# A change to a kernel

A Trainium2 kernel in Tile for eight cores. Each change is traced through the code before it is run; then its result is given, and at the end why.

## The inputs

From the reference program:

~~~python
D_MODEL = 1024
BATCH = 1
SEQ = 512
DEPTH = 2
RET_HEADS = 8
RET_DK = 64
RET_DV = 128
RET_CHUNK = 128
RET_THETA = 10000.0
DSA_HEADS = 8
DSA_DIM = 64
ROT_DIM = DSA_DIM // 4
ROPE_THETA = 500000.0
IDX_HEADS = 4
IDX_DIM = 64
TOPK_MAX = 256
Q_BLOCK = 128
RWKV_HEADS = 8
RWKV_DIM = 64
DECAY_LORA = 64
AAA_LORA = 64
GATE_LORA = 128
RWKV_GN_EPS = 64e-5
D_FF = 2816
RMS_EPS = 1e-6
NEG_INF = -1e30
N_BRANCH = 3
RET_WIDTH = RET_HEADS * RET_DV
DSA_WIDTH = DSA_HEADS * DSA_DIM
RWKV_WIDTH = RWKV_HEADS * RWKV_DIM
RET_SIZES = (RET_HEADS * RET_DK, RET_HEADS * RET_DK, RET_HEADS * RET_DV, RET_HEADS * RET_DV)
DSA_SIZES = (DSA_HEADS * DSA_DIM, DSA_DIM, DSA_DIM, IDX_HEADS * IDX_DIM, IDX_DIM, IDX_HEADS)
RWKV_SIZES = (RWKV_WIDTH, RWKV_WIDTH, RWKV_WIDTH, DECAY_LORA, AAA_LORA, GATE_LORA)
GATE_COLS = N_BRANCH * D_MODEL
GROUP_SIZES = (sum(RET_SIZES), sum(DSA_SIZES), sum(RWKV_SIZES), GATE_COLS)
N_IN = sum(GROUP_SIZES)
~~~

The reference program's inputs, by name, type and shape, before any split over the cores:

~~~text
x: bfloat16 [1, 512, 1024]
norm_ffa: bfloat16 [2, 1024]
ffa_w_in: bfloat16 [2, 1024, 5632]
ffa_w_out: bfloat16 [2, 2816, 1024]
norm_mix: bfloat16 [2, 1024]
w_in: bfloat16 [2, 1024, 8900]
rwkv_mu: bfloat16 [2, 1792]
rwkv_w0: bfloat16 [2, 512]
rwkv_w2: bfloat16 [2, 64, 512]
rwkv_a0: bfloat16 [2, 512]
rwkv_a2: bfloat16 [2, 64, 512]
rwkv_g2: bfloat16 [2, 128, 512]
rwkv_k_k: bfloat16 [2, 512]
rwkv_k_a: bfloat16 [2, 512]
rwkv_r_k: bfloat16 [2, 8, 64]
rwkv_ln_w: bfloat16 [2, 512]
rwkv_ln_b: bfloat16 [2, 512]
p_ret: bfloat16 [2, 1024, 1024]
p_dsa: bfloat16 [2, 512, 1024]
p_rwkv: bfloat16 [2, 512, 1024]
w_out: bfloat16 [2, 1024, 1024]
norm_ffb: bfloat16 [2, 1024]
ffb_w_in: bfloat16 [2, 1024, 5632]
ffb_w_out: bfloat16 [2, 2816, 1024]
norm_final: bfloat16 [1024]
~~~

## The kernel

This version passes the check below. Parts that the changes do not touch are left out, as marked.

~~~python
import numpy as np
import ml_dtypes
import concourse.bass as bass
from concourse import mybir
from concourse.kernels.custom_comms.mesh import tile_mesh_einops_device
BF = mybir.dt.bfloat16
F32 = mybir.dt.float32
AF = mybir.ActivationFunctionType
OP = mybir.AluOpType
AX = mybir.AxisListType
W8 = ("core_a", "core_b", "hbm")
G8 = [list(range(8))]
T, D, L = 512, 1024, 2
FS = 352
HT = 256
EPS = 1e-6
NEG = -1e30
BIG = float(np.float32(ml_dtypes.bfloat16(1e30)))
C_RQ, C_RK, C_RV, C_RG = 0, 64, 128, 256
C_R, C_K, C_WA, C_G, C_V, C_DV = 384, 448, 512, 640, 768, 832
C_DK, C_KI, C_GATE, C_DQ, C_QI, C_W = 896, 960, 1024, 1408, 1920, 2176
NCOL = 2180
# ... lines 23 to 33 left out
def _tables():
    bf = ml_dtypes.bfloat16
    t = {}
    eye = np.eye(128, dtype=np.float32)
# ... lines 38 to 45 left out
    C = np.concatenate([rc.T, rc.T], 0)
    S = np.concatenate([-rs.T, rs.T], 0)
    t["ropeC"] = np.concatenate([C, C * 0.125], 0).astype(bf)
    t["ropeS"] = np.concatenate([S, S * 0.125], 0).astype(bf)
    perm = np.zeros((128, 128), np.float32)
# ... lines 51 to 55 left out
    C = np.ones((64, T))
    S = np.zeros((64, T))
# ... lines 58 to 63 left out
    perm = np.zeros((128, 128), np.float32)
    for m in range(128):
        d = m % 64
        if d < 16:
            perm[m - d + (d + 8) % 16, m] = 1
    t["permD"] = perm.astype(bf)
    own = np.array([[(j // 32) * 256 + 32 * c + j % 32 for j in range(64)] for c in range(8)])
# ... lines 71 to 77 stand in the diff
    t["decay"] = np.stack([np.where(rel >= 0, np.exp(lg[c] * np.maximum(rel, 0)), 0.0) for c in range(8)]).astype(np.float32)
    i = np.arange(128)
    lo = (i[None, :] < i[:, None]).astype(np.float32)
    t["mA"] = lo.astype(bf)
    t["mE"] = np.concatenate([lo.T, (i[:, None] <= i[None, :]).astype(np.float32)], 1).astype(bf)
    lv = []
    for l in range(7):
        b = 1 << l
# ... lines 86 to 92 stand in the diff
    nc = tc.nc
    V, A, PE, P, SP = nc.vector, nc.scalar, nc.tensor, nc.gpsimd, nc.sync
# ... lines 95 to 97 left out
    tabs = {k: nc.inline_tensor(v, name="tb_" + k) for k, v in _tables().items()}
    probe = globals().get("_probe")
# ... lines 100 to 109 left out
    with const as cp, wts as wp, act as ap, one as op_, psA as pa, psB as pb:
        def mmt(shape=(128, 2, HT), dt=F32):
            return pa.tile(list(shape), dt, name="mm", tag="mm")
        def hdt(shape, dt=F32):
            return pb.tile(list(shape), dt, name="hd", tag="hd")
        xin = cp.tile([128, 4, 128], BF, name="xin")
        SP.dma_start(out=xin[:], in_=ins["x"][0, :, :].rearrange("(a p) d -> p a d", p=128))
        ct = {}
# ... lines 118 to 129 left out
        ident = ct["identb"]
        W = {}
# ... lines 132 to 157 left out
            g2 = wp.tile([128, 64], BF, name="g2", tag="g2")
# ... lines 159 to 176 left out
            wm = wp.tile([128, 8, NCOL], BF, name="wm", tag="wm", bufs=1)
# ... lines 178 to 202 left out
            pd = wp.tile([128, 4, 128], BF, name="pd", tag="pd", bufs=1)
# ... lines 204 to 212 left out
        identf = ct["identf"]
        load_ffn(0, "a")
        load_small(1)
# ... lines 216 to 222 stand in the diff
        ctab("cscore", BF, True)
# ... lines 224 to 230 left out
        onesb = cp.tile([128, 1], BF, name="onesb")
# ... lines 232 to 240 left out
        xr = [cp.tile([128, HT], F32, name=f"xr{h}") for h in range(2)]
# ... lines 242 to 252 left out
        def send_a(h, g):
            m = ap.tile([128, HT + 6], BF, name="msg", tag=f"msg{h}")
            P.memset(m[:, 0:2], 0.0)
            sq = ap.tile([128, HT], BF, name="sq", tag=f"sq{h}")
            A.activation(sq[:], xr[h][:], AF.Square)
            A.activation(m[:, 2 : HT + 2], xr[h][:], AF.Copy, scale=g)
            return m, sq
        def send_b(h, msq):
            m, sq = msq
            ps = hdt([128, 2])
            for j in range(2):
                PE.matmul(ps[:, j : j + 1], sq[:, 128 * j : 128 * j + 128], onesb[:], start=True, stop=True)
            V.tensor_copy(m[:, HT + 2 : HT + 4], ps[:])
            V.tensor_tensor(out=m[:, HT + 4 : HT + 6], in0=ps[:], in1=m[:, HT + 2 : HT + 4], op=OP.subtract)
            xg = ap.tile([128, 8, HT + 6], BF, name="xg", tag=f"xg{h}")
            gather(xg[:], m[:], "R p f -> S p R f", f"h{h}")
            return xg
        def send_x(h, g):
            return send_b(h, send_a(h, g))
        def stat_a(xg, h):
            ss = ap.tile([128, 2], F32, name="ss", tag=f"ss{h}")
            V.tensor_reduce(out=ss[:], in_=xg[:, :, HT + 2 : HT + 6].rearrange("p r (q t) -> p t r q", q=2), axis=AX.XY, op=OP.add)
            rt = ap.tile([128, 2], F32, name="rt", tag=f"rt{h}")
            rsq(rt[:], ss[:], 2, 1.0 / D, EPS)
            return rt
        def stat_b(rt, h):
            ps = hdt([128, HT])
            for j in range(2):
                PE.matmul(ps[:, 128 * j : 128 * j + 128], rt[:, j : j + 1].to_broadcast([128, 128]), identf[:], start=True, stop=True)
            rb = ap.tile([128, HT], F32, name="rb", tag=f"rb{h}")
            A.activation(rb[:], ps[:], AF.Copy)
            return rb
        def stat(xg, h):
            return stat_b(stat_a(xg, h), h)
        class Ffn:
            def __init__(self, l, s, h):
                self.wi, self.wo, self.h = W["ffi", l, s], W["ffo", l, s], h
                self.xg, self.acts, self.ps = xs[h], [], {}
# ... lines 291 to 299 left out
                g = ap.tile([128, HT], F32, name="fg", tag="fg", bufs=2)
# ... lines 301 to 303 left out
                u = ap.tile([128, HT], F32, name="fu", tag="fu", bufs=2)
# ... lines 305 to 325 left out
            def sum(self):
                h = self.h
                ps = hdt([128, HT])
                for r in range(8):
                    PE.matmul(ps[:], ident[:], self.rcv[:, r, :], start=(r == 0), stop=(r == 7))
# ... lines 331 to 337 stand in the diff
                    rt0 = stat_a(f0.xg, 0)
# ... lines 339 to 341 left out
                    if pend:
                        pend[0].sum()
                        msq = send_a(1, pend[1])
# ... lines 345 to 369 left out
                    if gn is not None:
                        msq = send_a(0, gn)
                    f1.ev(2)
                    f1.out(0)
                    if gn is not None:
                        xs[0] = send_b(0, msq)
                    for b in range(1, 4):
# ... lines 377 to 386 stand in the diff
            om = op_.tile([128, 14], F32, name="om", tag="om")
            V.tensor_scalar(out=om[:], in0=pf[:], scalar1=-1.0, scalar2=1.0, op0=OP.mult, op1=OP.add)
# ... lines 389 to 391 left out
            V.tensor_scalar(out=ka1[:], in0=pf[:, 10:11], scalar1=-0.5, scalar2=1.0, op0=OP.mult, op1=OP.add)
# ... lines 393 to 404 stand in the diff
                    V.tensor_copy(xo[:, :, 64 * d + 32 * h : 64 * d + 32 * h + 32], xg[:, :, bass.ds(pidv * 32 + 2, 32)])
            def projF(c0, h, prev=0):
                ps = mmt((128, HT + prev))
                for k in range(8):
                    PE.matmul(ps[:], wm[:, k, c0 : c0 + 128], xgs[h][:, k, 2 - prev : HT + 2], start=(k == 0), stop=(k == 7))
                return ps
            kT = op_.tile([65, T], BF, name="kT", tag="kT")
            kiT = op_.tile([128, T], BF, name="kiT", tag="kiT")
# ... lines 413 to 415 left out
            P.memset(kT[64:65, :], 1.0)
# ... lines 417 to 425 stand in the diff
                V.tensor_tensor(out=t1[:], in0=k0[:], in1=C[:, sl(h)], op=OP.mult)
                t2 = ap.tile([128, HT], BF, name="dk2", tag="dk2")
                V.tensor_tensor(out=t2[:], in0=p2[:], in1=S[:, sl(h)], op=OP.mult)
# ... lines 429 to 435 stand in the diff
                return tmp
            def shift_b(dst, ps, tmp, mucol, a, b):
                V.scalar_tensor_tensor(out=dst, in0=ps[a:b, 0:HT], scalar=pf[a:b, mucol : mucol + 1], in1=tmp[a:b, :], op0=OP.mult, op1=OP.add)
# ... lines 439 to 446 left out
            eL = op_.tile([64, T], F32, name="eL", tag="eL")
# ... lines 448 to 452 left out
            WU = op_.tile([128, 4, 128], BF, name="WU", tag="WU")
            QcT = op_.tile([64, 4, 64], F32, name="QcT", tag="QcT")
            Nc = op_.tile([64, 4, 64], F32, name="Nc", tag="Nc")
            Rt = op_.tile([64, T], BF, name="Rt", tag="Rt")
            yw = [None, None]
            def rwkv_a(h):
                s = sl(h)
                ps = projF(C_WA, h, 1)
                wa = ap.tile([128, HT], BF, name="wa", tag="wa")
# ... lines 462 to 473 stand in the diff
                kn = ap.tile([128, 2], F32, name="kn", tag="kn")
# ... lines 475 to 480 left out
                tw = ap.tile([64, HT], F32, name="tw", tag="tw")
                A.activation(tw[:], pl[:], AF.Tanh, bias=hf[0:64, 7:8], scale=0.5)
                ta = ap.tile([64, HT], F32, name="ta", tag="ta")
# ... lines 484 to 490 stand in the diff
                enL = ap.tile([64, HT], F32, name="enL", tag="enL")
                A.activation(enL[:], Lc[:], AF.Exp, scale=-1.0)
# ... lines 493 to 498 stand in the diff
                kk = ap.tile([64, HT], F32, name="kk", tag="kk")
# ... lines 500 to 502 left out
                kh = ap.tile([64, HT], F32, name="kh", tag="kh")
# ... lines 504 to 511 left out
            def rwkv_v(h):
                s = sl(h)
                ps = projF(C_V, h, 1)
# ... lines 515 to 520 stand in the diff
                A.activation(vT[:, 2 * h : 2 * h + 2, :], pt2[:, :, 0:64], AF.Copy)
                A.activation(vd[:, 2 * h : 2 * h + 2, 0:64], pt2[:, :, 64:128], AF.Copy)
            def rwkv_g(h):
                s = sl(h)
                ps = projF(C_G, h, 1)
                gl = ap.tile([128, HT], BF, name="gl", tag="gl")
                tmp = shift_a(ps, 5, 128)
# ... lines 528 to 533 stand in the diff
                pbn = hdt([64, HT])
                PE.matmul(pbn[:], rkm[:], rk_[:, s], start=True, stop=True)
                V.tensor_tensor(out=bon[:, s], in0=pbn[:], in1=vv[0:64, s], op=OP.mult)
# ... lines 537 to 539 left out
            def rwkv_b1(h):
                cs_ = (2 * h, 2 * h + 1)
                p1 = hdt([128, 2, 256])
# ... lines 543 to 549 left out
                mE = ct["mE"][:].unsqueeze(1).to_broadcast([128, 2, 256])
                V.tensor_tensor(out=e1, in0=p1[:], in1=mE, op=OP.mult)
                X = ap.tile([128, 2, 2, 128], BF, name="X", tag=f"X{h}", bufs=2)
                V.tensor_tensor(out=X[:, 0, :, :], in0=p3[:], in1=ct["mL0"][:].unsqueeze(1).to_broadcast([128, 2, 128]), op=OP.mult)
                P.tensor_tensor(out=X[:, 0, :, :], in0=X[:, 0, :, :], in1=idb, op=OP.add)
# ... lines 555 to 564 stand in the diff
                for j, c in enumerate(cs_):
                    ar = AR[:, c, :, :].rearrange("p a t -> p (a t)")
# ... lines 567 to 572 stand in the diff
                    PE.transpose(pt[:, j, 1, :], Kh[:, ch(c)], ident[0:64, 0:64])
                    PE.transpose(pt[:, j, 2, :], AR[:, c, 0, :], ident[0:64, 0:64])
# ... lines 575 to 580 left out
            def inv_p(h, lv):
                X, AT = Xs[h], ATs[h]
                pp1 = hdt([128, 2, 128])
                for j in range(2):
                    PE.matmul(pp1[:, j, :], AT[:, lv, j, :], X[:, 0, j, :], start=True, stop=True)
                P1 = ap.tile([128, 2, 128], BF, name="P1", tag=f"P1{h}", bufs=2)
                A.activation(P1[:], pp1[:], AF.Copy)
                return P1
# ... lines 589 to 602 stand in the diff
                X = Xs[h]
# ... lines 604 to 610 stand in the diff
                    PE.matmul(pq[:, 1, j, :], BKT[:, c, 0, :], WU[:, c, 64:128], start=True, stop=False)
                    PE.matmul(pq[:, 1, j, :], BKT[:, c, 1, :], vT[:, c, :], start=False, stop=True)
                V.tensor_tensor(out=QcT[:, 2 * h : 2 * h + 2, :], in0=pq[:, 0, :, :], in1=identf[0:64, 0:64].unsqueeze(1).to_broadcast([64, 2, 64]), op=OP.add)
                for j, c in enumerate(cs_):
                    A.activation(Nc[:, c, :], pq[:, 1, j, :], AF.Copy, scale=eL[:, 128 * c + 127 : 128 * c + 128])
                prt = hdt([64, 2, 128])
# ... lines 617 to 635 stand in the diff
                for j, c in enumerate((2 * h, 2 * h + 1)):
# ... lines 637 to 639 left out
                    if c > 0:
# ... lines 641 to 658 stand in the diff
                V.tensor_tensor(out=yc[:], in0=yc[:], in1=pk[:], op=OP.mult)
                V.scalar_tensor_tensor(out=yc[:], in0=yc[:], scalar=pf[0:64, 13:14], in1=bon[:, s], op0=OP.add, op1=OP.add)
# ... lines 661 to 665 left out
            qr = op_.tile([64, T], BF, name="qr", tag="qr")
            kr = op_.tile([64, T], BF, name="kr", tag="kr")
            vr = op_.tile([128, 4, 128], BF, name="vr", tag="vr")
# ... lines 669 to 712 stand in the diff
            gth = op_.tile([128, 3, T], BF, name="gth", tag="gth")
            def gates(h):
# ... lines 715 to 725 stand in the diff
                for k in range(8):
# ... lines 727 to 732 stand in the diff
                A.activation(QP[:, :, 0, :], psq[0:64, 0:256].rearrange("p (j d) -> p j d", d=64), AF.Copy)
                A.activation(QA[:, 8:12, :], psq[0:64, 256:512].rearrange("p (j d) -> p j d", d=64), AF.Copy)
# ... lines 735 to 746 left out
# ... lines 747 to 752 stand in the diff
                for j in range(4):
                    PE.transpose(pst[0:64, 4 + j, :], QA[:, 8 + j, :], ident[0:64, 0:64])
                qiT = op_.tile([128, 4, 64], BF, name="qiT", tag="qiT")
# ... lines 756 to 761 stand in the diff
                            PE.matmul(ps[64 * kh : 64 * kh + 64, q, :], qiT[64:128, 2 * hp + q, :], kiT[64:128, HT * kh : HT * kh + HT], start=True, stop=True)
                    rl = ap.tile([128, 2, HT], F32, name="rl", tag="rl")
                    A.activation(rl[:], ps[:], AF.Relu)
# ... lines 765 to 814 stand in the diff
                        PE.matmul(pav[:, a, :], pT[:, c, 128 * a : 128 * a + 128], vd[:, c, :], start=(c == 0), stop=(c == 3))
                rec = op_.tile([128, 4, 1], F32, name="rec", tag="rec")
# ... lines 817 to 822 stand in the diff
                ydm = op_.tile([128, 4, 2, 32], BF, name="ydm", tag="ydm")
                V.tensor_copy(ydm[0:64, :, :, :].rearrange("p a h t -> p a (h t)"), pyt[:, :, 0:64])
# ... lines 825 to 885 stand in the diff
            V.tensor_copy(gv[:], W["pv", l][:, 0:3])
            gvs.append(gv)
# ... lines 888 to 902 stand in the diff
            A.activation(xb[:], xr[h][:], AF.Copy, scale=gff[:])
# ... lines 904 to 914 left out
            fg = ap.tile([128, 8, 2, 130], BF, name="xg", tag=f"xg{h}")
# ... lines 916 to 929 left out
~~~

## The check

Each version is built for the chip and then run in the instruction-level simulator with its race detector on. The run must end, and the outputs must be finite and agree with the reference within bounds. A version can fail by a data race, a semaphore race, a deadlock, NaN or inf, wrong values, a read of memory that it has not written, or a refusal by the build. The simulator fills memory that was never written with NaN and refuses most reads of bytes that still belong to an earlier tile. Tile gives a tile its slot at its first write; tiles of one tag take their slots in the order in which the code first writes them, while other ready work may be reordered; a deadlock over slots is found when the kernel is built.

## Change 1, to the kernel above

~~~diff
--- before.py
+++ after.py
@@ -71,7 +71,8 @@
     own2 = np.concatenate([own, own], 1)
     t["ownCS"] = np.stack([np.concatenate([dc[own2[c]], ds_[own2[c]]], 1) for c in range(8)]).astype(np.float32)
     cb = np.where(np.arange(T)[None, None, :] <= own[:, :, None], 0.0, NEG)
-    t["cbias"] = np.where(cb == 0, NEG, 2 * NEG).astype(bf)
+    cbi = np.where(cb == 0, NEG, 2 * NEG)
+    t["cbias"] = np.concatenate([cbi[:, :, :256], cbi[:, :, 256:]], 1).astype(bf)
     t["cscore"] = np.concatenate([cb[:, :, :256], cb[:, :, 256:]], 1).astype(bf)
     lg = np.log1p(-(2.0 ** (-5.0 - np.arange(8))))
     rel = np.arange(T)[None, :] - np.arange(128)[:, None]
@@ -86,7 +87,8 @@
         lv.append(((i[:, None] // (2 * b) == i[None, :] // (2 * b)) & ((i[:, None] // b) % 2 == 1) & ((i[None, :] // b) % 2 == 0)).astype(np.float32))
     t["mL0"] = lv[0].astype(bf)
     t["mLT"] = np.concatenate([m.T for m in lv], 1).astype(bf)
-    t["i64r"] = np.tile(np.eye(64), (1, 8)).astype(bf)
+    e8 = np.tile(np.eye(64), (1, 8))
+    t["i64z"] = np.concatenate([np.concatenate([e8, 0 * e8], 0), np.concatenate([0 * e8, e8], 0)], 1).astype(bf)
     t["cent"] = (np.eye(64) - 1.0 / 64).astype(bf)
     return t
 def kernel(tc, ins, outs):
@@ -216,7 +218,7 @@
         gfin = cp.tile([128, 1], BF, name="gfin")
         SP.dma_start(out=gfin[:], in_=ins["norm_final"][:].unsqueeze(1))
         load_vecs(0)
-        for k in ("dsaC", "dsaS", "permD", "mA", "mE", "mL0", "mLT", "i64r", "cent", "ropeC", "ropeS", "permR"):
+        for k in ("dsaC", "dsaS", "permD", "mA", "mE", "mL0", "mLT", "i64z", "cent", "ropeC", "ropeS", "permR"):
             ctab(k)
         ctab("ownCS", F32, True)
         ctab("cbias", BF, True)
@@ -331,7 +333,7 @@
                 V.scalar_tensor_tensor(out=xr[h][:], in0=ps[:], scalar=0.25, in1=xr[h][:], op0=OP.mult, op1=OP.add)
         ET = mybir.EngineType
         def ffns(stages):
-            with tc.manual_schedule(engines={ET.PE, ET.DVE, ET.Activation}):
+            if True:
                 pend = None
                 for l, s, gn in stages:
                     f0 = Ffn(l, s, 0)
@@ -377,10 +379,16 @@
                         f1.out(b)
                     f1.a2a()
                     pend = (f1, gn)
-                pend[0].sum()
-                if pend[1] is not None:
-                    xs[1] = send_b(1, send_a(1, pend[1]))
-        def mixer(l, xgs, nxt):
+                p_, hold = pend, []
+                def t0():
+                    p_[0].sum()
+                    if p_[1] is not None:
+                        hold.append(send_a(1, p_[1]))
+                def t1():
+                    xs[1] = send_b(1, hold[0])
+                return t0, t1
+        def mixer(l, tail, g2):
+            xgs = [xs[0], None]
             wm = W["wm", l]
             pf = op_.tile([128, 14], F32, name="pf", tag="pf")
             V.tensor_copy(pf[:], W["pv", l][:])
@@ -393,12 +401,13 @@
             rkm = op_.tile([64, 64], BF, name="rkm", tag="rkm")
             V.tensor_copy(rkm[:], pf[0:64, 11:12].to_broadcast([64, 64]))
             xo = op_.tile([128, 8, 128], BF, name="xo", tag="xo")
-            for h in range(2):
+            def norm(h, rb):
                 xg = xgs[h]
-                rb = stat(xg, h)
                 for k in (0, 4):
-                    xs = xg[:, k : k + 4, 2 : HT + 2]
-                    V.tensor_tensor(out=xs, in0=xs, in1=rb[:].unsqueeze(1).to_broadcast([128, 4, HT]), op=OP.mult)
+                    x_ = xg[:, k : k + 4, 2 : HT + 2]
+                    V.tensor_tensor(out=x_, in0=x_, in1=rb[:].unsqueeze(1).to_broadcast([128, 4, HT]), op=OP.mult)
+            def own(h):
+                xg = xgs[h]
                 if h:
                     P.tensor_copy(xg[:, :, 1:2], xgs[0][:, :, HT + 1 : HT + 2])
                 for d in range(2):
@@ -417,9 +426,11 @@
             P.memset(vd[:, :, 64:65], 1.0)
             def sl(h):
                 return slice(HT * h, HT * h + HT)
-            def rope(ps, h, perm, C, S, o0, o1):
-                k0 = ap.tile([128, HT], BF, name="dk0", tag="dk0")
+            def rope(c0, h, perm, C, S, o0, o1):
+                ps = projF(c0, h)
+                k0 = ap.tile([128, HT], BF, name="dk0", tag="dk0", bufs=2)
                 A.activation(k0[:], ps[:], AF.Copy)
+                yield
                 p2 = hdt([128, HT])
                 PE.matmul(p2[:], perm[:], k0[:], start=True, stop=True)
                 t1 = ap.tile([128, HT], BF, name="dk1", tag="dk1")
@@ -429,7 +440,7 @@
                 V.tensor_tensor(out=o0, in0=t1[0:64, :], in1=t2[0:64, :], op=OP.add)
                 V.tensor_tensor(out=o1, in0=t1[64:128, :], in1=t2[64:128, :], op=OP.add)
             def dsa_k(h):
-                rope(projF(C_DK, h), h, ct["permD"], ct["dsaC"], ct["dsaS"], kT[0:64, sl(h)], kiT[64:128, sl(h)])
+                return rope(C_DK, h, ct["permD"], ct["dsaC"], ct["dsaS"], kT[0:64, sl(h)], kiT[64:128, sl(h)])
             def shift_a(ps, mucol, n):
                 tmp = ap.tile([128, HT], F32, name="tsm", tag="tsm", bufs=2)
                 A.activation(tmp[0:n, :], ps[0:n, 1 : HT + 1], AF.Copy, scale=om[0:n, mucol : mucol + 1])
@@ -462,12 +473,14 @@
                 tmp = shift_a(ps, 4, 128)
                 shift_b(wa[:], ps, tmp, 4, 0, 128)
                 A.activation(wa[0:64, :], wa[0:64, :], AF.Tanh)
+                yield
                 ps = projF(C_R, h, 1)
                 tmp = shift_a(ps, 3, 128)
                 shift_b(kS[:, s], ps, tmp, 3, 64, 128)
                 shift_b(rS[:, s], ps, tmp, 3, 0, 64)
                 ksq = ap.tile([64, HT], BF, name="ksq", tag="ksq")
                 A.activation(ksq[:], kS[:, s], AF.Square, scale=pf[0:64, 9:10])
+                yield
                 pn = hdt([128, 2])
                 for j in range(2):
                     PE.matmul(pn[:, j : j + 1], ksq[:, 128 * j : 128 * j + 128], onesb[0:64, :], start=True, stop=True)
@@ -484,7 +497,7 @@
                 A.activation(ta[:], pl2[:], AF.Tanh, bias=hf[0:64, 8:9], scale=0.5)
                 lw = ap.tile([64, HT], F32, name="lw", tag="lw")
                 c0 = -0.5 * float(np.exp(-0.5))
-                V.tensor_scalar(out=lw[:], in0=tw[:], scalar1=c0, scalar2=c0, op0=OP.mult, op1=OP.add)
+                P.tensor_scalar(out=lw[:], in0=tw[:], scalar1=c0, scalar2=c0, op0=OP.mult, op1=OP.add)
                 Lc = ap.tile([64, HT], F32, name="Lc", tag="Lc")
                 V.tensor_tensor_scan(out=Lc[:], data0=scanm[:], data1=lw[:], initial=0.0, op0=OP.mult, op1=OP.add)
                 P.tensor_tensor(out=lw[:], in0=Lc[:], in1=lw[:], op=OP.subtract)
@@ -493,6 +506,7 @@
                 A.activation(eL[:, s], Lc[:], AF.Exp)
                 eLp = ap.tile([64, HT], F32, name="eLp", tag="eLp")
                 A.activation(eLp[:], lw[:], AF.Exp)
+                yield
                 pk = hdt([64, HT])
                 for j in range(2):
                     PE.matmul(pk[:, 128 * j : 128 * j + 128], kn[:, j : j + 1].to_broadcast([128, 64]), identf[:], start=True, stop=True)
@@ -515,6 +529,7 @@
                 tmp = shift_a(ps, 6, 64)
                 shift_b(vv[0:64, s], ps, tmp, 6, 0, 64)
                 A.activation(vv[64:128, s], ps[64:128, 1 : HT + 1], AF.Copy)
+                yield
                 pt2 = hdt([128, 2, 128], BF)
                 for j in range(2):
                     PE.transpose(pt2[:, j, :], vv[:, HT * h + 128 * j : HT * h + 128 * j + 128], ident[:])
@@ -528,6 +543,7 @@
                 shift_b(gl[:], ps, tmp, 5, 0, 128)
                 A.activation(gl[:], gl[:], AF.Tanh, scale=0.5)
                 P.tensor_scalar(out=sgl[:, s], in0=gl[:], scalar1=0.5, scalar2=0.5, op0=OP.mult, op1=OP.add)
+                yield
                 pg = hdt([64, HT])
                 PE.matmul(pg[:], W["g2", l][:], sgl[:, s], start=True, stop=True)
                 A.activation(gR[:, s], pg[:], AF.Copy)
@@ -555,10 +571,16 @@
                 AT = ap.tile([128, 7, 2, 128], BF, name="ATl", tag="snd", bufs=2)
                 at = E1[:, 2 * h : 2 * h + 2, 0, :]
                 for lv in range(7):
-                    eng = V if lv < 3 else P
+                    eng = V if lv < 2 else P
                     eng.tensor_tensor(out=AT[:, lv, :, :], in0=at, in1=ct["mLT"][:, 128 * lv : 128 * lv + 128].unsqueeze(1).to_broadcast([128, 2, 128]), op=OP.mult)
                 V.tensor_tensor(out=X[:, 1, :, :], in0=AT[:, 0, :, :], in1=idb, op=OP.add)
                 Xs[h], ATs[h] = X, AT
+                yield
+                for lv in range(1, 7):
+                    P1 = inv_p(h, lv)
+                    yield
+                    inv_x(h, lv, P1)
+                    yield
             def rwkv_b2(h):
                 cs_ = (2 * h, 2 * h + 1)
                 p2 = hdt([128, 2, 256])
@@ -567,6 +589,7 @@
                     PE.matmul(p2[:, j, :], Kh[:, ch(c)], ar, start=True, stop=True)
                 e2 = E2[:, 2 * h : 2 * h + 2, :, :].rearrange("p c a t -> p c (a t)")
                 V.tensor_tensor(out=e2, in0=p2[:], in1=ct["mE"][:].unsqueeze(1).to_broadcast([128, 2, 256]), op=OP.mult)
+                yield
                 pt = hdt([128, 2, 4, 64], BF)
                 for j, c in enumerate(cs_):
                     PE.transpose(pt[:, j, 0, :], Bh[:, ch(c)], ident[0:64, 0:64])
@@ -589,14 +612,16 @@
             def inv_x(h, lv, P1):
                 X = Xs[h]
                 Xn = ap.tile([128, 2, 2, 128], BF, name="X", tag=f"X{h}", bufs=2)
-                pd_ = hdt([128, 2, 2, 128])
                 if lv < 6:
+                    p0 = hdt([128, 2, 128])
+                    PE.matmul(p0[:], ident[:], X[:, 0, :, :], start=True, stop=False)
                     for j in range(2):
-                        PE.matmul(pd_[:, 0, j, :], X[:, 1, j, :], P1[:, j, :], start=True, stop=True)
+                        PE.matmul(p0[:, j, :], X[:, 1, j, :], P1[:, j, :], start=False, stop=(j == 1))
+                    A.activation(Xn[:, 0, :, :], p0[:], AF.Copy)
+                p1 = hdt([128, 2, 128])
                 for j in range(2):
-                    PE.matmul(pd_[:, 1, j, :], P1[:, j, :], X[:, 1, j, :], start=True, stop=True)
-                a = 0 if lv < 6 else 1
-                V.tensor_tensor(out=Xn[:, a:2, :, :], in0=pd_[:, a:2, :, :], in1=X[:, a:2, :, :], op=OP.add)
+                    PE.matmul(p1[:, j, :], P1[:, j, :], X[:, 1, j, :], start=True, stop=True)
+                V.tensor_tensor(out=Xn[:, 1, :, :], in0=p1[:], in1=X[:, 1, :, :], op=OP.add)
                 Xs[h] = Xn
             def rwkv_c(h):
                 cs_ = (2 * h, 2 * h + 1)
@@ -604,7 +629,8 @@
                 pwu = hdt([128, 2, 128])
                 for j, c in enumerate(cs_):
                     PE.matmul(pwu[:, j, :], X[:, 1, j, :], WUr[:, c, :], start=True, stop=True)
-                V.tensor_copy(WU[:, 2 * h : 2 * h + 2, :], pwu[:])
+                A.activation(WU[:, 2 * h : 2 * h + 2, :], pwu[:], AF.Copy)
+                yield
                 pq = hdt([64, 2, 2, 64])
                 for j, c in enumerate(cs_):
                     PE.matmul(pq[:, 0, j, :], WU[:, c, 0:64], BKT[:, c, 0, :], start=True, stop=True)
@@ -617,19 +643,25 @@
                 for j, c in enumerate(cs_):
                     PE.matmul(prt[:, j, :], WU[:, c, 0:64], E1[:, c, 1, :], start=True, stop=True)
                 V.tensor_tensor(out=Rt[:, sl(h)].rearrange("p (c t) -> p c t", c=2), in0=prt[:], in1=AR[:, 2 * h : 2 * h + 2, 1, :], op=OP.add)
+                yield
+                for c in (0, 1) if h == 0 else (2,):
+                    rwkv_s(c)
+                    yield
+                yield from rwkv_y(h)
             Sb4 = [None] * 4
-            def rwkv_s():
-                S = Nc[:, 0, :]
-                for c in range(3):
-                    if c > 0:
-                        p_s = hdt([64, 64])
-                        PE.matmul(p_s[:], QcT[:, c, :], S, start=True, stop=True)
-                        Sn = ap.tile([64, 64], F32, name="Sn", tag="Sn", bufs=2)
-                        V.scalar_tensor_tensor(out=Sn[:], in0=p_s[:], scalar=eL[:, 128 * c + 127 : 128 * c + 128], in1=Nc[:, c, :], op0=OP.mult, op1=OP.add)
-                        S = Sn[:]
-                    Sb = ap.tile([64, 64], BF, name="Sb", tag="Sb", bufs=3)
-                    A.activation(Sb[:], S, AF.Copy)
-                    Sb4[c + 1] = Sb
+            St = [None]
+            def rwkv_s(c):
+                if c == 0:
+                    St[0] = Nc[:, 0, :]
+                else:
+                    p_s = hdt([64, 64])
+                    PE.matmul(p_s[:], QcT[:, c, :], St[0], start=True, stop=True)
+                    Sn = ap.tile([64, 64], F32, name="Sn", tag="Sn", bufs=2)
+                    V.scalar_tensor_tensor(out=Sn[:], in0=p_s[:], scalar=eL[:, 128 * c + 127 : 128 * c + 128], in1=Nc[:, c, :], op0=OP.mult, op1=OP.add)
+                    St[0] = Sn[:]
+                Sb = ap.tile([64, 64], BF, name="Sb", tag="Sb", bufs=3)
+                A.activation(Sb[:], St[0], AF.Copy)
+                Sb4[c + 1] = Sb
             def rwkv_y(h):
                 s = sl(h)
                 py = hdt([64, HT])
@@ -641,18 +673,21 @@
                         PE.matmul(o, Sb4[c][:], Rt[:, ch(c)], start=False, stop=True)
                 yb = ap.tile([64, HT], BF, name="yb", tag="yb")
                 A.activation(yb[:], py[:], AF.Copy)
+                yield
                 pc = hdt([64, HT])
                 PE.matmul(pc[:], ct["cent"][:], yb[:], start=True, stop=True)
                 ysq = ap.tile([64, HT], BF, name="ysq", tag="ysq")
                 A.activation(ysq[:], pc[:], AF.Square)
                 yc = ap.tile([64, HT], F32, name="yc", tag="kk")
                 V.tensor_scalar(out=yc[:], in0=pc[:], scalar1=pf[0:64, 12:13], scalar2=None, op0=OP.mult)
+                yield
                 pn = hdt([128, 2])
                 for j in range(2):
                     PE.matmul(pn[:, j : j + 1], ysq[:, 128 * j : 128 * j + 128], onesb[0:64, :], start=True, stop=True)
                 yn = ap.tile([128, 2], F32, name="yn", tag="yn")
                 V.tensor_copy(yn[:], pn[:])
                 rsq(yn[:], yn[:], 2, 1.0 / 64, 64e-5)
+                yield
                 pk = hdt([64, HT])
                 for j in range(2):
                     PE.matmul(pk[:, 128 * j : 128 * j + 128], yn[:, j : j + 1].to_broadcast([128, 64]), identf[:], start=True, stop=True)
@@ -669,44 +704,55 @@
             yr = [None, None]
             sgs = [None, None]
             def ret_a(h):
-                rope(projF(C_RQ, h), h, ct["permR"], ct["ropeC"], ct["ropeS"], qr[:, sl(h)], kr[:, sl(h)])
-                ps = mmt((128, 2, 128))
-                for j in range(2):
-                    for k in range(8):
-                        PE.matmul(ps[:, j, :], xgs[h][:, k, 2 + 128 * j : 130 + 128 * j], wm[:, k, C_RV : C_RV + 128], start=(k == 0), stop=(k == 7))
-                A.activation(vr[:, 2 * h : 2 * h + 2, :], ps[:], AF.Copy)
                 ps = projF(C_RG, h)
                 th_ = ap.tile([128, HT], F32, name="fth", tag="fth", bufs=2)
                 A.activation(th_[:], ps[:], AF.Tanh, scale=0.5)
                 sg = ap.tile([128, HT], F32, name="sg", tag=f"sg{h}")
                 V.scalar_tensor_tensor(out=sg[:], in0=th_[:], scalar=1.0, in1=ps[:], op0=OP.add, op1=OP.mult)
                 sgs[h] = sg
+                yield
+                yield from rope(C_RQ, h, ct["permR"], ct["ropeC"], ct["ropeS"], qr[:, sl(h)], kr[:, sl(h)])
+                yield
+                ps = mmt((128, 2, 128))
+                for j in range(2):
+                    for k in range(8):
+                        PE.matmul(ps[:, j, :], xgs[h][:, k, 2 + 128 * j : 130 + 128 * j], wm[:, k, C_RV : C_RV + 128], start=(k == 0), stop=(k == 7))
+                A.activation(vr[:, 2 * h : 2 * h + 2, :], ps[:], AF.Copy)
             def ret_b(h):
                 sg = sgs[h]
                 po = mmt((128, HT))
                 nb = 2 * h + 2
+                ems = []
                 for b in range(nb):
                     i0 = max(128 * b, HT * h)
                     n = HT * h + HT - i0
                     pss = hdt([128, HT])
                     PE.matmul(pss[:, 0:n], kr[:, 128 * b : 128 * b + 128], qr[:, i0 : i0 + n], start=True, stop=True)
-                    em = ap.tile([128, HT], BF, name="em", tag="em", bufs=2)
+                    em = ap.tile([128, HT], BF, name="em", tag="em", bufs=3)
                     V.tensor_tensor(out=em[:, 0:n], in0=pss[:, 0:n], in1=ct["decay"][:, i0 - 128 * b : i0 - 128 * b + n], op=OP.mult)
-                    PE.matmul(po[:, HT - n : HT], vr[:, b, :], em[:, 0:n], start=(b == 0), stop=(b == nb - 1))
+                    ems.append((em, n))
+                    if b % 2:
+                        yield
+                        for q in (b - 1, b):
+                            em, n = ems[q]
+                            PE.matmul(po[:, HT - n : HT], vr[:, q, :], em[:, 0:n], start=(q == 0), stop=(q == nb - 1))
                 osq = ap.tile([128, HT], BF, name="osq", tag="osq")
                 A.activation(osq[:], po[:], AF.Square)
+                V.scalar_tensor_tensor(out=sg[:], in0=sg[:], scalar=0.5, in1=po[:], op0=OP.mult, op1=OP.mult)
+                yield
                 pn = hdt([128, 2])
                 for j in range(2):
                     PE.matmul(pn[:, j : j + 1], osq[:, 128 * j : 128 * j + 128], onesb[:], start=True, stop=True)
                 on = ap.tile([128, 2], F32, name="on", tag="on")
                 V.tensor_copy(on[:], pn[:])
                 rsq(on[:], on[:], 2, 1.0 / 128, EPS)
-                V.scalar_tensor_tensor(out=sg[:], in0=sg[:], scalar=0.5, in1=po[:], op0=OP.mult, op1=OP.mult)
+                yield
                 pk = hdt([128, HT])
                 for j in range(2):
                     PE.matmul(pk[:, 128 * j : 128 * j + 128], on[:, j : j + 1].to_broadcast([128, 128]), identf[:], start=True, stop=True)
                 ym = ap.tile([128, HT], BF, name="yrm", tag=f"yrm{h}")
                 V.tensor_tensor(out=ym[:], in0=sg[:], in1=pk[:], op=OP.mult)
+                yield
                 yg = ap.tile([128, 8, HT], BF, name="ygr", tag="snd", bufs=2)
                 gather(yg[:], ym[:], "R p f -> S p R f", f"r{h}")
                 yr[h] = yg
@@ -715,11 +761,12 @@
                 for b in range(3):
                     ps = projF(C_GATE + 128 * b, h)
                     A.activation(gth[:, b, sl(h)], ps[:], AF.Tanh, scale=0.5)
+                    yield
             qT = op_.tile([65, T], BF, name="qT", tag="qT")
             sc = op_.tile([128, HT], F32, name="sc", tag="sc")
-            scf = op_.tile([64, 512], F32, name="scf", tag="scf")
+            scw = op_.tile([128, HT], F32, name="scw", tag="scw")
             srt = op_.tile([128, 128], F32, name="srt", tag="srt")
-            mb = op_.tile([64, 512], BF, name="mb", tag="mb")
+            mb = op_.tile([128, HT], BF, name="mb", tag="mb")
             def dsa_q():
                 psq = mmt((128, 512))
                 psi = mmt((128, 260))
@@ -727,6 +774,7 @@
                     PE.matmul(psi[:], xo[:, k, :], wm[:, k, C_QI : C_QI + 260], start=(k == 0), stop=(k == 7))
                 for k in range(8):
                     PE.matmul(psq[:], xo[:, k, :], wm[:, k, C_DQ : C_DQ + 512], start=(k == 0), stop=(k == 7))
+                yield
                 QA = op_.tile([64, 12, 64], BF, name="QA", tag="QA")
                 QP = QA[:, 0:8, :].rearrange("p (j two) d -> p j two d", two=2)
                 A.activation(QP[:, :, 1, :], psi[0:64, 0:256].rearrange("p (j d) -> p j d", d=64), AF.Copy)
@@ -747,6 +795,7 @@
                 V.tensor_tensor(out=r4[:], in0=QA[:, :, 8:16], in1=cob, op=OP.mult)
                 V.tensor_tensor(out=QA[:, :, 0:8], in0=r1[:], in1=r2[:], op=OP.subtract)
                 V.tensor_tensor(out=QA[:, :, 8:16], in0=r3[:], in1=r4[:], op=OP.add)
+                yield
                 pst = hdt([128, 8, 64], BF)
                 for j in range(4):
                     PE.transpose(pst[:, j, :], QA[:, 2 * j : 2 * j + 2, :].rearrange("p a d -> p (a d)"), ident[0:64, 0:64])
@@ -756,6 +805,7 @@
                 A.activation(qiT[64:128, :, :], pst[64:128, 0:4, :], AF.Copy)
                 A.activation(qT[0:64, :], pst[0:64, :, :].rearrange("p a b -> p (a b)"), AF.Copy)
                 for hp in range(2):
+                    yield
                     ps = hdt([128, 2, HT])
                     for q in range(2):
                         for kh in range(2):
@@ -765,50 +815,65 @@
                     for q in range(2):
                         hh = 2 * hp + q
                         V.scalar_tensor_tensor(out=sc[:], in0=rl[:, q, :], scalar=wo_[:, hh : hh + 1], in1=(ct["cscore"][:] if hh == 0 else sc[:]), op0=OP.mult, op1=OP.add)
-                P.tensor_copy(scf[:, 0:HT], sc[0:64, :])
-                P.tensor_copy(scf[:, HT:512], sc[64:128, :])
             def topk():
                 for r in range(16):
-                    V.max(out=srt[:, 8 * r : 8 * r + 8], in_=sc[:])
+                    src = sc if r == 0 else scw
+                    V.max(out=srt[:, 8 * r : 8 * r + 8], in_=src[:])
                     if r < 15:
-                        V.match_replace(out=sc[:], in_to_replace=srt[:, 8 * r : 8 * r + 8], in_values=sc[:], imm_value=-3e30)
-                sr2 = op_.tile([64, 128], F32, name="sr2", tag="sr2")
-                V.tensor_copy(sr2[:], srt[64:128, :])
-                mm_ = op_.tile([64, 128], F32, name="mm_", tag="mm_")
-                V.tensor_tensor(out=mm_[:], in0=srt[0:64, :], in1=sr2[:, ::-1], op=OP.max)
-                th = op_.tile([64, 1], F32, name="th", tag="th")
+                        V.match_replace(out=scw[:], in_to_replace=srt[:, 8 * r : 8 * r + 8], in_values=src[:], imm_value=-3e30)
+                    yield
+                srs = op_.tile([128, 128], F32, name="srs", tag="srs")
+                A.activation(srs[0:64, :], srt[64:128, :], AF.Copy)
+                V.tensor_copy(srs[64:128, :], srt[0:64, :])
+                yield
+                mm_ = op_.tile([128, 128], F32, name="mm_", tag="mm_")
+                V.tensor_tensor(out=mm_[:], in0=srt[:], in1=srs[:, ::-1], op=OP.max)
+                th = op_.tile([128, 1], F32, name="th", tag="th")
                 V.tensor_reduce(out=th[:], in_=mm_[:], axis=AX.X, op=OP.min)
-                eq = op_.tile([64, 512], BF, name="eq", tag="eq")
-                V.tensor_scalar(out=eq[:], in0=scf[:], scalar1=th[:], scalar2=None, op0=OP.is_equal)
-                cum = op_.tile([64, 512], BF, name="cum", tag="cum")
-                V.tensor_tensor_scan(out=cum[:], data0=onesb[0:64, 0:1].to_broadcast([64, 512]), data1=eq[:], initial=0.0, op0=OP.mult, op1=OP.add)
-                gt = op_.tile([64, 512], BF, name="gt", tag="gt")
-                cnt = op_.tile([64, 1], F32, name="cnt", tag="cnt")
-                V.tensor_scalar(out=gt[:], in0=scf[:], scalar1=th[:], scalar2=0.0, op0=OP.is_gt, op1=OP.add, accum_out=cnt[:])
-                need = op_.tile([64, 1], F32, name="need", tag="need")
+                gt = op_.tile([128, HT], BF, name="gt", tag="gt")
+                cnt = op_.tile([128, 1], F32, name="cnt", tag="cnt")
+                V.tensor_scalar(out=gt[:], in0=sc[:], scalar1=th[:], scalar2=0.0, op0=OP.is_gt, op1=OP.add, accum_out=cnt[:])
+                eq = op_.tile([128, HT], BF, name="eq", tag="eq")
+                V.tensor_scalar(out=eq[:], in0=sc[:], scalar1=th[:], scalar2=None, op0=OP.is_equal)
+                sw = op_.tile([128, 2], F32, name="sw", tag="sw")
+                P.memset(sw[:, 1:2], 0.0)
+                V.tensor_copy(sw[0:64, 0:1], cnt[64:128, :])
+                V.tensor_copy(sw[64:128, 0:1], cnt[0:64, :])
+                cum = op_.tile([128, HT], BF, name="cum", tag="cum")
+                V.tensor_tensor_scan(out=cum[:], data0=onesb[:, 0:1].to_broadcast([128, HT]), data1=eq[:], initial=0.0, op0=OP.mult, op1=OP.add)
+                V.tensor_copy(sw[64:128, 1:2], cum[0:64, HT - 1 : HT])
+                need = op_.tile([128, 1], F32, name="need", tag="need")
                 V.tensor_scalar(out=need[:], in0=cnt[:], scalar1=-1.0, scalar2=128.0, op0=OP.mult, op1=OP.add)
+                V.tensor_tensor(out=need[:], in0=need[:], in1=sw[:, 0:1], op=OP.subtract)
+                V.tensor_tensor(out=need[:], in0=need[:], in1=sw[:, 1:2], op=OP.subtract)
                 V.scalar_tensor_tensor(out=eq[:], in0=cum[:], scalar=need[:], in1=eq[:], op0=OP.is_le, op1=OP.mult)
                 V.tensor_tensor(out=gt[:], in0=gt[:], in1=eq[:], op=OP.add)
                 V.scalar_tensor_tensor(out=mb[:], in0=gt[:], scalar=BIG, in1=ct["cbias"][:], op0=OP.mult, op1=OP.add)
+            ydgs = [None]
             def attend():
                 mx = op_.tile([128, 4], F32, name="mx", tag="mx")
                 for a in range(4):
                     ps = hdt([128, 512])
                     PE.matmul(ps[:], qT[0:64, 128 * a : 128 * a + 128], kT[0:64, :], start=True, stop=False)
-                    PE.matmul(ps[:], ct["i64r"][:, 0:128], mb[:], start=False, stop=True)
+                    for kh in range(2):
+                        PE.matmul(ps[:, HT * kh : HT * kh + HT], ct["i64z"][:, 512 * kh : 512 * kh + 128], mb[:], start=False, stop=(kh == 1))
                     V.reduce_max(out=mx[:, a : a + 1], in_=ps[:], axis=AX.X)
+                    yield
                 nmx = op_.tile([128, 4], BF, name="nmx", tag="nmx")
                 V.tensor_scalar(out=nmx[:], in0=mx[:], scalar1=-1.0, scalar2=None, op0=OP.mult)
+                yield
                 pmx = hdt([1, 512])
                 for a in range(4):
                     PE.matmul(pmx[:, 128 * a : 128 * a + 128], nmx[:, a : a + 1], ident[:], start=True, stop=True)
                 A.activation(qT[64:65, :], pmx[:], AF.Copy)
                 pT = ap.tile([128, 4, 512], BF, name="pT", tag="xg0")
                 for c in range(4):
+                    yield
                     ps = hdt([128, 512])
-                    PE.matmul(ps[:], mb[:, 128 * c : 128 * c + 128], ct["i64r"][:], start=True, stop=False)
+                    PE.matmul(ps[:], mb[:, 128 * (c % 2) : 128 * (c % 2) + 128], ct["i64z"][:, 512 * (c // 2) : 512 * (c // 2) + 512], start=True, stop=False)
                     PE.matmul(ps[:], kT[:, 128 * c : 128 * c + 128], qT[:], start=False, stop=True)
                     A.activation(pT[:, c, :], ps[:], AF.Exp, scale=0.125)
+                yield
                 pav = hdt([128, 4, 65])
                 for a in range(4):
                     for c in range(4):
@@ -817,6 +882,7 @@
                 V.reciprocal(rec[:], pav[:, :, 64:65])
                 yd = op_.tile([128, 4, 64], BF, name="yd", tag="yd")
                 V.tensor_tensor(out=yd[:], in0=pav[:, :, 0:64], in1=rec[:].to_broadcast([128, 4, 64]), op=OP.mult)
+                yield
                 pyt = hdt([64, 4, 128], BF)
                 for a in range(4):
                     PE.transpose(pyt[:, a, :], yd[:, a, :], ident[:])
@@ -825,61 +891,111 @@
                 A.activation(ydm[64:128, :, :, :].rearrange("p a h t -> p a (h t)"), pyt[:, :, 64:128], AF.Copy)
                 ydg = ap.tile([128, 8, 4, 2, 32], BF, name="ydg", tag="xg1")
                 gather(ydg[:].rearrange("p r a h t -> p r (a h t)"), ydm[:].rearrange("p a h t -> p (a h t)"), "R p f -> S p R f", "d")
-                return ydg
-            dsa_k(0)
-            rwkv_a(0)
-            dsa_k(1)
-            dsa_q()
-            rwkv_a(1)
-            topk()
-            for h in range(2):
-                rwkv_b1(h)
-            for h in range(2):
-                rwkv_v(h)
-            for h in range(2):
-                rwkv_b2(h)
-            fill = [lambda: ret_a(0), lambda: ret_a(1), lambda: rwkv_g(0), lambda: rwkv_g(1), lambda: gates(0), lambda: gates(1)]
-            for lv in range(1, 7):
-                P1s = [inv_p(h, lv) for h in range(2)]
-                for h in range(2):
-                    inv_x(h, lv, P1s[h])
-                fill[lv - 1]()
-            for h in range(2):
-                rwkv_c(h)
-            rwkv_s()
-            for h in range(2):
-                rwkv_y(h)
-            for h in range(2):
-                ret_b(h)
-            ydg = attend()
-            if probe:
-                probe(tc, l, dict(locals(), xr=xr))
-            for h in range(2):
-                mg = ap.tile([128, HT], F32, name="mg", tag="tw")
+                ydgs[0] = ydg
+            mgs, mgbs = [None, None], [None, None]
+            def mrg_r(h):
+                mg = ap.tile([128, HT], F32, name="mg", tag=f"sg{h}")
                 ps = mmt((128, HT))
                 for r in range(8):
                     PE.matmul(ps[:], W["pr", l][:, r, :], yr[h][:, r, :], start=(r == 0), stop=(r == 7))
                 V.scalar_tensor_tensor(out=mg[:], in0=gth[:, 0, sl(h)], scalar=1.0, in1=ps[:], op0=OP.add, op1=OP.mult)
+                mgs[h] = mg
+                yield
+            def mrg_d(h):
+                ps = mmt((128, HT))
+                for a in range(4):
+                    PE.matmul(ps[:].rearrange("p (r t) -> p r t", r=8), W["pd", l][:, a, :], ydgs[0][:, :, a, h, :], start=(a == 0), stop=(a == 3))
+                m3 = ap.tile([128, HT], F32, name="m3", tag="fu", bufs=2)
+                V.scalar_tensor_tensor(out=m3[:], in0=gth[:, 1, sl(h)], scalar=1.0, in1=ps[:], op0=OP.add, op1=OP.mult)
+                V.tensor_tensor(out=mgs[h][:], in0=mgs[h][:], in1=m3[:], op=OP.add)
+                yield
+            def mrg_w(h):
                 ps = mmt((128, HT))
                 for r in range(8):
                     PE.matmul(ps[:], W["pw", l][:, r, :], yw[h][:, r, :], start=(r == 0), stop=(r == 7))
-                m2 = ap.tile([128, HT], F32, name="m2", tag="ta")
+                m2 = ap.tile([128, HT], F32, name="m2", tag="fg", bufs=2)
                 V.scalar_tensor_tensor(out=m2[:], in0=gth[:, 2, sl(h)], scalar=1.0, in1=ps[:], op0=OP.add, op1=OP.mult)
-                P.tensor_tensor(out=mg[:], in0=mg[:], in1=m2[:], op=OP.add)
-                ps = mmt((128, HT))
-                for a in range(4):
-                    PE.matmul(ps[:].rearrange("p (r t) -> p r t", r=8), W["pd", l][:, a, :], ydg[:, :, a, h, :], start=(a == 0), stop=(a == 3))
-                m3 = ap.tile([128, HT], F32, name="m3", tag="lw")
-                V.scalar_tensor_tensor(out=m3[:], in0=gth[:, 1, sl(h)], scalar=1.0, in1=ps[:], op0=OP.add, op1=OP.mult)
                 mm2 = ap.tile([128, HT], BF, name="mgb", tag=f"mgb{h}")
-                V.tensor_tensor(out=mm2[:], in0=mg[:], in1=m3[:], op=OP.add)
+                V.tensor_tensor(out=mm2[:], in0=mgs[h][:], in1=m2[:], op=OP.add)
                 mgg = ap.tile([128, 8, HT], BF, name="rcv", tag="rcv", bufs=2)
                 gather(mgg[:], mm2[:], "R p f -> S p R f", f"h{h}")
+                yield
                 ps = hdt([128, HT])
                 for r in range(8):
                     PE.matmul(ps[:], W["wo", l][:, r, :], mgg[:, r, :], start=(r == 0), stop=(r == 7))
                 V.scalar_tensor_tensor(out=xr[h][:], in0=ps[:], scalar=0.5, in1=xr[h][:], op0=OP.mult, op1=OP.add)
-                nxt(h)
+                msq = send_a(h, g2)
+                yield
+                xs[h] = send_b(h, msq)
+            class Ch:
+                def __init__(self, g, *deps):
+                    self.g, self.deps, self.on, self.done = g, deps, False, False
+                def step(self):
+                    if not self.on:
+                        self.on = True
+                        for d in self.deps:
+                            fin(d)
+                    if not self.done:
+                        try:
+                            next(self.g)
+                        except StopIteration:
+                            self.done = True
+            def fin(g):
+                while not g.done:
+                    g.step()
+            def mixrun(seq):
+                for g in seq:
+                    g.step()
+            rt0 = stat_a(xgs[0], 0)
+            rb0 = stat_b(rt0, 0)
+            tail[0]()
+            norm(0, rb0)
+            own(0)
+            dk0, dk1 = Ch(dsa_k(0)), Ch(dsa_k(1))
+            a0, a1, v0, v1 = Ch(rwkv_a(0)), Ch(rwkv_a(1)), Ch(rwkv_v(0)), Ch(rwkv_v(1))
+            i0, i1 = Ch(rwkv_b1(0), a0), Ch(rwkv_b1(1), a1)
+            b0, b1 = Ch(rwkv_b2(0), a0, v0), Ch(rwkv_b2(1), a1, v1)
+            gg0, gg1 = Ch(rwkv_g(0), a0, v0), Ch(rwkv_g(1), a1, v1)
+            c0 = Ch(rwkv_c(0), i0, b0)
+            c1 = Ch(rwkv_c(1), i1, b1, c0)
+            ra0, ra1 = Ch(ret_a(0)), Ch(ret_a(1))
+            rb_0, rb_1 = Ch(ret_b(0), ra0), Ch(ret_b(1), ra0, ra1)
+            q = Ch(dsa_q(), dk0, dk1)
+            t = Ch(topk(), q)
+            at = Ch(attend(), t, v0, v1)
+            ga0, ga1 = Ch(gates(0)), Ch(gates(1))
+            mixrun([a0, dk0])
+            tail[1]()
+            xgs[1] = xs[1]
+            mixrun([a0, dk0, v0, a0, ra0, v0, a0, ra0])
+            fin(a0)
+            rt1 = stat_a(xgs[1], 1)
+            mixrun([i0, ra0])
+            rb1 = stat_b(rt1, 1)
+            norm(1, rb1)
+            own(1)
+            mixrun([dk1, i0, q, dk1, i0, q, b0, i0, a1, q, i0, b0, q, i0, a1, q, i0])
+            mixrun([v1, ra0, t, i0, a1, t, t, i0, ra1, t, a1, t, t, i0, v1, t, i0, ra1, t, t, i0])
+            mixrun([i0, i1, b1, t, t, ra1, c0, i1, b1, ra1, t, t, i1, c0, gg0, t, t, i1, c0, t, t, ga0, i1, gg0, c0, t])
+            mixrun([i1, t, c0, rb_0, i1, ga0, at, c0, i1, rb_0, at, c0, i1, ga0, at, rb_0, i1, at, c0, gg1, at, rb_0, i1, ga0, at, i1, rb_0, at, gg1, i1, at, ga1, i1, at, i1])
+            fin(c0)
+            fin(rb_0)
+            mixrun([at, c1, at, ga1, c1, rb_1, at, ga1, c1, rb_1])
+            fin(at)
+            mixrun([c1, rb_1, c1, rb_1, rb_1, c1, rb_1])
+            mr0, md0, mw0 = Ch(mrg_r(0), ga0, rb_0), Ch(mrg_d(0), at), Ch(mrg_w(0), gg0, c0)
+            mr1, md1, mw1 = Ch(mrg_r(1), ga1, rb_1), Ch(mrg_d(1), at), Ch(mrg_w(1), gg1, c1)
+            fin(i1)
+            fin(gg1)
+            mixrun([mr0, c1, md0, mw0, c1])
+            fin(rb_1)
+            fin(c1)
+            mixrun([mr1, md1, mw0, mw1])
+            fin(mw0)
+            fin(mw1)
+            if probe:
+                ydg = ydgs[0]
+                probe(tc, l, dict(locals(), xr=xr))
         gvs = []
         for l in range(L):
             gv = cp.tile([128, 3], F32, name=f"gv{l}")
@@ -888,15 +1004,13 @@
         xs = [None, None]
         for h in range(2):
             xs[h] = send_x(h, gvs[0][:, 0:1])
-        def sender(g):
-            def f(h):
-                xs[h] = send_x(h, g)
-            return f
-        ffns([(0, "a", gvs[0][:, 1:2])])
-        mixer(0, list(xs), sender(gvs[0][:, 2:3]))
-        ffns([(0, "b", gvs[1][:, 0:1]), (1, "a", gvs[1][:, 1:2])])
-        mixer(1, list(xs), sender(gvs[1][:, 2:3]))
-        ffns([(1, "b", None)])
+        with tc.manual_schedule(engines={ET.PE, ET.DVE, ET.Activation}):
+            tl = ffns([(0, "a", gvs[0][:, 1:2])])
+            mixer(0, tl, gvs[0][:, 2:3])
+            tl = ffns([(0, "b", gvs[1][:, 0:1]), (1, "a", gvs[1][:, 1:2])])
+            mixer(1, tl, gvs[1][:, 2:3])
+            tl = ffns([(1, "b", None)])
+            tl[0]()
         for h in range(2):
             m = ap.tile([128, 2, 128 + 2], BF, name="fmsg", tag="fmsg")
             xb = ap.tile([128, HT], BF, name="xb", tag="xb")
~~~

### Trace

1. Hunks in order.
- `cbias`: [8,64,512] becomes [8,128,256]. `i64r` [64,512] becomes `i64z` [128,1024]; the `ctab` list follows.
- `ffns`: the inner `manual_schedule` goes, and the tail for half 1 is returned as `t0`, `t1`.
- `mixer(l, tail, g2)`: `norm` and `own` are split.
- `rope`, `rwkv_*` except `rwkv_s`, `ret_*`, `gates`, `dsa_q`, `topk` and `attend` become generators. `dk0` gets bufs 2, `em` 3, and `lw` moves to Pool.
- `inv_x`: the addend goes through PE in `p0`; `p1` is a separate `hd` tile.
- `rwkv_s(c)` runs per chunk.
- `topk` works on 128 partitions: `scw`, `srs`, `sw`, `mb` [128,256].
- `attend` uses `i64z`.
- Merge is split into `mrg_r`, `mrg_d`, `mrg_w`, with tags `sg{h}`, `fg`, `fu`. The `Ch` scheduler is new.
- One `manual_schedule` covers PE, DVE and Activation for all the `ffns` and `mixer` calls.

2. Layout of `mb`. Partition p<64 holds query p, keys 0..255; partition 64+p holds the same query, keys 256..511. `cscore` was already so, and `cbias` now matches. The columns of `i64z` are [e8;0], then [0;e8].
- First use: for kh=1, `i64z[:, 512:640]` picks partition 64+m%64 into `ps[:, 256:512]`.
- Second use, c=3: `mb[:, 128:256]` against `i64z[:, 512:1024]` gives key 384+i and query n%64 of the upper half.
- The zero blocks multiply values of at most about 1e30 in magnitude, so no NaN arises. The first matmul covers all 512 columns with `start=True`, so the bits are set and the halves add. Both uses close.

3. Mixed K in one bank: does K=64 followed by K=128 risk two row tiles colliding? The Trainium skill's PSUM page warns of different row tiles on one bank. Both start at row 0, so they overlap in array rows and are not disjoint row tiles. The TensorE page says matmuls complete in program order. Closed.

4. `topk`. At r=0, `src` is `sc` and `match_replace` writes all of `scw`. Later trips read `scw`, so `sc` survives for `is_gt` and `is_equal`.
- `srs` is fully written, lower half by ACT and upper by DVE. On either half `max(srt[i], srs[127-i])` gives the same top-128 set, hence the same `th`.
- `sw` column 0 is written on both halves. Column 1 is zeroed by Pool, then partitions 64..127 receive `cum[0:64, 255]`.
- `need` = 128 - own count - other count - ties of the lower half, on the upper half only. This keeps index order among ties.
- `cum` reaches at most 256, exact in bf16. The inputs of each two-input op start on partition 0. Closed.

5. `inv_x`. Before: `X1^T P1 + X0`. Now the identity matmul writes `X[:,0]` over 256 columns with `start=True`, then j=0 and j=1 add with `start=False`. One bank, 1 KiB, one group. `p1` is another tile, and two live tiles never share a bank. At lv=6 `Xn[:,0]` is unwritten; does anything read it? `rwkv_c` reads only `X[:, 1, j, :]`, and the chain ends at `range(1, 7)`. Closed.

6. Scan state. c0 runs `rwkv_s(0)` and `rwkv_s(1)`; c1 runs `rwkv_s(2)`. `rwkv_y(0)` needs `Sb4[1]`; `rwkv_y(1)` needs `Sb4[2]` and `Sb4[3]`. `Sb` has bufs=3 and holds all three; `Sn` has bufs=2. `c1` names `c0` as dependency, so order holds.

7. Undeclared dependency: the end of `rwkv_y` reads `bon`, but c0 does not name gg0. Steps of c0: WU, pq/prt, s(0), s(1), py, pc, pn, pk. The third list holds `gg0` twice before the fourth `c0`, and `rwkv_g` finishes `bon` on step 2, so c0's eighth step is later. gg1 also runs twice before c1 starts. Closed by those lists.

8. First reads for half 1. `xgs[1] = xs[1]` follows `tail[1]()`. Until `own(1)` only h=0 chains run, apart from `stat_a`, `stat_b` and `norm(1, rb1)`. `own(1)` fills column 1 and `xo` before `dk1` and `q`. The local `xs` became `x_`, so `xs[h] = send_b(...)` reaches the kernel's list.

9. Slots, with three engines fixed in program order. Which tiles live across a yield?
- `mm`: `psq` and `psi` stay live while only dk1's rest and i0 run, both on `hd`. `po` of `rb_1` is live while one `ga1` projection runs: two tiles, which `dsa_q` already needs. For h=0 `po` is written and read in step 2.
- `hd`: every tile is evacuated in its own step.
- `em`: two live, three slots. `dk0`: one rope at a time is mostly open, never more than two.
- `kk`: `yc` shares it with `rwkv_a`. a1 has four steps, and all are in the two lists before c0 begins.
- `snd`: AT0, AT1, then yr0, yr1. i0 is finished before c0, i1 finishes on its 14th step, and neither gather is on an engine of the fixed order.
- `X{h}`: old and new only.

10. `pT` takes tag `xg0`. If it has one slot, it is enough that every read of `xgs[0]` comes first. `pT` is first written in step 7 of `at`. ga0 makes its third projection before `at` step 3; ra0 and gg0 are done earlier. Closed.

11. `ydg` takes tag `xg1`. Steps of `at`: four maxima, nmx, pmx, c=0..3, pav, then transposes and gather as step 12. The long list gives 9 steps; the next list gives 10, 11 and 12, and only then the third `ga1`. So `projF(C_GATE + 256, 1)` reads `xgs[1]` after the code line that gathers into `ydg`. A cycle? The release of `xgs[1]` waits on those PE matmuls, which need only `wm`, `xgs[1]` and an `mm` bank, nothing from `ydg`. The gather's receiving write is not PE, DVE or ACT arithmetic in the printed code, and the first PE reader of `ydg` is `mrg_d`, much later. The gather waits, PE goes on, and the slot frees. The body of `gather` is left out, so its issuing queue is not shown. No cycle in the printed lines.

12. Merge. `mg` takes `sg{h}` after `rb_h` is finished through `mr0` and `mr1`. `md0` follows `mr0`, which finished ga0; `md1` follows `mr1`. `mw0` runs after `md0`, and `mw1` after `md1`. The new `xg1` write in `send_b(1)` comes after both reads of `ydg`. `rcv`: `mgg` 0 and 1 use two slots. The tag of `yw` is left out.

13. Tail. `t0` finishes the sum and `send_a(1)`, `t1` sends. The last stage has gain None; `tl[0]()` updates `xr[1]` before the output loop and `t1` is rightly not called.

14. Pool `lw` reads SBUF fp32 only, legal for that engine. Space: `i64z` adds 1 KiB, `dk0` and `em` 1 KiB, `srs` 0.5 KiB; `scf` to `scw`, `eq`, `gt`, `cum`, `mb` and `cbias` give back more. No growth.

15. Weighing. No printed line leads to a wrong value, an unwritten read or a slot cycle. The riskiest new access is the `ydg` gather into `xg1` ahead of ga1's last projection; it is closed because that projection depends on nothing from `ydg`. What remains is a slot deadlock through hidden loads or the hidden gather under the wider fixed order. The forecast is a pass.

Verdict before the run: it passes the check (chance of passing: 80 in 100).

### Result

The version passed the check.

## Why change 1 passed

A near version read memory that it had not written, or went out of bounds:

~~~text
concourse.bass_interp.WorkerFailure: Worker process crashed during simulation: 1 (exit code 1), 2 (exit code 1), 3 (exit code 1), 4 (exit code 1), 5 (exit code 1), 6 (exit code 1), 7 (exit code 1), 8 (exit code 1)
Worker 1 raised RuntimeError: Attempt to read data for sbuf tensor vr_667 (id: 132) accessed memory that's uninitialized
(The other workers' errors are in this exception's `raised`, and on stderr.)
~~~

From that version to this one (the hunks that bear on the fault; one other is left out):

~~~diff
--- before.py
+++ after.py
@@ -928,11 +928,23 @@
                 yield
                 xs[h] = send_b(h, msq)
+            class Ch:
+                def __init__(self, g, *deps):
+                    self.g, self.deps, self.on, self.done = g, deps, False, False
+                def step(self):
+                    if not self.on:
+                        self.on = True
+                        for d in self.deps:
+                            fin(d)
+                    if not self.done:
+                        try:
+                            next(self.g)
+                        except StopIteration:
+                            self.done = True
             def fin(g):
-                for _ in g:
-                    pass
+                while not g.done:
+                    g.step()
             def mixrun(seq):
                 for g in seq:
-                    if next(g, None) is None:
-                        pass
+                    g.step()
             rt0 = stat_a(xgs[0], 0)
             rb0 = stat_b(rt0, 0)
@@ -940,10 +952,17 @@
             norm(0, rb0)
             own(0)
-            dk0, dk1, a0, a1, v0, v1 = dsa_k(0), dsa_k(1), rwkv_a(0), rwkv_a(1), rwkv_v(0), rwkv_v(1)
-            i0, i1, b0, b1 = rwkv_b1(0), rwkv_b1(1), rwkv_b2(0), rwkv_b2(1)
-            c0, c1, gg0, gg1 = rwkv_c(0), rwkv_c(1), rwkv_g(0), rwkv_g(1)
-            ra0, ra1, rb_0, rb_1 = ret_a(0), ret_a(1), ret_b(0), ret_b(1)
-            q, t, at = dsa_q(), topk(), attend()
-            ga0, ga1 = gates(0), gates(1)
+            dk0, dk1 = Ch(dsa_k(0)), Ch(dsa_k(1))
+            a0, a1, v0, v1 = Ch(rwkv_a(0)), Ch(rwkv_a(1)), Ch(rwkv_v(0)), Ch(rwkv_v(1))
+            i0, i1 = Ch(rwkv_b1(0), a0), Ch(rwkv_b1(1), a1)
+            b0, b1 = Ch(rwkv_b2(0), a0, v0), Ch(rwkv_b2(1), a1, v1)
+            gg0, gg1 = Ch(rwkv_g(0), a0, v0), Ch(rwkv_g(1), a1, v1)
+            c0 = Ch(rwkv_c(0), i0, b0)
+            c1 = Ch(rwkv_c(1), i1, b1, c0)
+            ra0, ra1 = Ch(ret_a(0)), Ch(ret_a(1))
+            rb_0, rb_1 = Ch(ret_b(0), ra0), Ch(ret_b(1), ra0, ra1)
+            q = Ch(dsa_q(), dk0, dk1)
+            t = Ch(topk(), q)
+            at = Ch(attend(), t, v0, v1)
+            ga0, ga1 = Ch(gates(0)), Ch(gates(1))
             mixrun([a0, dk0])
             tail[1]()
@@ -957,5 +976,5 @@
             own(1)
             mixrun([dk1, i0, q, dk1, i0, q, b0, i0, a1, q, i0, b0, q, i0, a1, q, i0])
-            mixrun([v1, t, i0, a1, t, t, i0, ra1, t, a1, t, t, i0, v1, t, i0, ra1, t, t, i0])
+            mixrun([v1, ra0, t, i0, a1, t, t, i0, ra1, t, a1, t, t, i0, v1, t, i0, ra1, t, t, i0])
             mixrun([i0, i1, b1, t, t, ra1, c0, i1, b1, ra1, t, t, i1, c0, gg0, t, t, i1, c0, t, t, ga0, i1, gg0, c0, t])
             mixrun([i1, t, c0, rb_0, i1, ga0, at, c0, i1, rb_0, at, c0, i1, ga0, at, rb_0, i1, at, c0, gg1, at, rb_0, i1, ga0, at, i1, rb_0, at, gg1, i1, at, ga1, i1, at, i1])
~~~

`ret_a` writes `vr[:, 2 * h : 2 * h + 2, :]` only after its third yield, so a chain needs four steps before `vr` exists.

In the near version `ra0` was stepped three times: twice in `[a0, dk0, v0, a0, ra0, v0, a0, ra0]` and once in `[i0, ra0]`. No later `ra0` step stands in the near lists. `ret_b(0)` in its second step reads `vr[:, q, :]` for q = 0 and 1, which nobody had written. The message names tensor `vr_667` as uninitialized. It does not name the reader, so that matmul is likely.

The passing version closes this twice. `mixrun([v1, ra0, t, i0, ...` supplies the fourth step, and `Ch(ret_b(0), ra0)` makes the first step of `rb_0` call `fin` on `ra0`. `Ch(ret_b(1), ra0, ra1)` does the same for both halves. Either guard alone would emit the write first (not run).

The deciding rule comes from the code and Python's generators: a body emits instructions only as far as it is advanced, and Tile orders only accesses that have been emitted. `rwkv_y` reading `bon` has no such dependency on `gg0`, so there the list order holds: the second `gg0` precedes the eighth step of `c0`.

On a chip. No chip run of this version is shown, and a pass in the simulator leaves that open.

The trace in hindsight. The forecast was right. No step counted `ra0` against the read of `vr`; step 10 only says "ra0 and gg0 are done earlier". Steps 7, 10 and 11 did count correctly.

False:
- Step 2, "at most about 1e30": `cbias` holds `2 * NEG`, so `mb` reaches about -2e30; still finite.
- Step 9, "only dk1's rest and i0 run": the first step of `q` finishes `dk1`, so only `i0` runs.
- Step 9, "live while one ga1 projection runs": `po` is first written in the second step of `rb_1`, after that `ga1`; none runs.
- Step 14, "srs 0.5 KiB": it replaces `sr2` of the same 512 bytes per partition, adding 0.

The pass settles the left-out `gather` and load slots for the build and simulator.

To carry over. When straight-line emission is split into generators stepped from hand-written lists, count each producer's steps to its last write and find the dependency or list entry that puts that step before the first consumer.
